# A change to a kernel

A Trainium2 kernel in Tile. Each change is traced through the code before it is run; then its result is given, and at the end why.

## The inputs

From the reference program:

~~~python
D_MODEL = 1024
BATCH = 1
SEQ = 256
DEPTH = 2
GRID_W = 64
CTX_LEN = 256
HEAD_DIM = 64
A_HEADS = 8
A_KV_HEADS = 2
B_HEADS = 8
NB_KH_MAX = 8
NB_KW = 16
C_HEADS = 16
C_KV_HEADS = 2
C_WINDOW = 128
Q_BLOCK = 128
D_FF = 2816
CONV_W = 3
ROPE_THETA = 10000.0
LN_EPS = 1e-5
RMS_EPS = 1e-6
NEG = -1e30
DN_ALPHA = (2 * DEPTH) ** 0.25
DN_BETA = (8 * DEPTH) ** -0.25
N_EVEN = (DEPTH + 1) // 2
N_ODD = DEPTH // 2
A_Q = A_HEADS * HEAD_DIM
A_KV = A_KV_HEADS * HEAD_DIM
B_W = B_HEADS * HEAD_DIM
EVEN_IN = A_Q + 2 * A_KV + 3 * B_W
EVEN_MIX = A_Q + B_W
C_Q = C_HEADS * HEAD_DIM
C_KV = C_KV_HEADS * HEAD_DIM
ODD_IN = C_Q + 2 * C_KV
ODD_MIX = C_Q
CHUNK = 64
EPS = 1e-6
MLA_HEADS = 6
MLA_Q_RANK = 256
MLA_KV_RANK = 128
MLA_NOPE = 64
MLA_ROPE = 32
MLA_V = 64
DIFF_HEADS = 6
DIFF_QK = 32
DIFF_V = 2 * DIFF_QK
CH_HEADS = 4
CH_HD = 64
CH_LEFT = 8
CH_BAND = (CH_LEFT + 1) * CHUNK
REL_MAX = 256
N_REL = REL_MAX + CHUNK
MLA_WIDTH = MLA_HEADS * MLA_V
DIFF_WIDTH = DIFF_HEADS * DIFF_V
def setup_inputs(seed=0):
    out = dict(first_inputs(seed))
    for name, value in second_inputs(seed + 1).items():
        if name != "x":
            out[name + "_2"] = value
    return out
def setup_inputs(seed=0):
    import zlib
    import numpy as np
    out = dict(_drawn_inputs(seed))
    spreads = {}
    factors = {'ev_q_gain': 8.0,
     'ev_k_gain': 8.0,
     'ev_rpb': 8.0,
     'od_sink': 8.0,
     'ffn_conv_b': 6.391,
     'attn_norm_2': 4.201,
     'mla_q_norm_2': 8.0,
     'mla_kv_norm_2': 6.359,
     'diff_norm_2': 32.078,
     'mla_out_norm_2': 23.999,
     'chunk_out_norm_2': 26.579,
     'ffn_norm_2': 7.429,
     'ffn_conv_b_2': 6.984,
     'final_norm_2': 26.992}
    for name, (base, spread) in spreads.items():
        noise = np.random.default_rng([zlib.crc32(name.encode()), seed]).standard_normal(out[name].shape)
        drawn = base * np.exp(spread * noise) if base else spread * noise
        out[name] = __import__('jax').numpy.asarray(drawn.astype(out[name].dtype))
    for name, factor in factors.items():
        out[name] = (out[name] * factor).astype(out[name].dtype)
    return out
~~~

## The kernel

This version passes the check below. Parts that the changes do not touch are left out, as marked.

~~~python
import math
from contextlib import ExitStack
import numpy as np
import concourse.bass as bass
import concourse.tile as tile
from concourse import mybir
from concourse._compat import with_exitstack
F32 = mybir.dt.float32
F32R = mybir.dt.float32r
I32 = mybir.dt.int32
AF = mybir.ActivationFunctionType
ALU = mybir.AluOpType
AX = mybir.AxisListType
P = 128
DM = 1024
KC = 8
DFF = 2816
NFF = 22
ALPHA = 4.0 ** 0.25
# ... lines 20 to 23 left out
    half = 32
# ... lines 25 to 32 left out
    first = np.zeros((128, 416), np.float32)
# ... lines 34 to 53 left out
def kernel_body(ctx: ExitStack, tc: tile.TileContext, I, out, dbg=None):
    nc = tc.nc
    dbg = dbg or {}
    const = ctx.enter_context(tc.tile_pool(name="const", bufs=1))
    stream = ctx.enter_context(tc.tile_pool(name="stream", bufs=1))
    stat = ctx.enter_context(tc.tile_pool(name="stat", bufs=1))
    uid = [0]
    def nm(s):
        uid[0] += 1
        return f"{s}{uid[0]}"
    nwork = {}
    work_pool = [None, None]
    def work_phase(**bufs):
        if work_pool[0] is not None:
            work_pool[0].close()
        nwork.clear()
        nwork.update(bufs)
        work_pool[0] = ExitStack()
        work_pool[1] = work_pool[0].enter_context(tc.tile_pool(name=nm("work"), bufs=1, reuse_waits="tile"))
    def wtile(tag, shape, dt):
        return work_pool[1].tile([P] + list(shape), dt, tag=tag, bufs=nwork[tag], name=nm(tag))
    nbank = {}
    bank_pool = [None, None]
    def psum_phase(**bufs):
# ... lines 78 to 82 left out
        bank_pool[1] = bank_pool[0].enter_context(tc.tile_pool(
            name=nm("psum"), bufs=1, space=bass.MemoryType.PSUM, reuse_waits="tile"))
    ctx.callback(lambda: [p[0].close() for p in (work_pool, bank_pool) if p[0]])
    def bt(shape, dt=F32):
        return wtile("b", shape, dt)
    def mt(shape, dt=F32):
        return wtile("m", shape, dt)
    def sm(shape, dt=F32):
        return wtile("s", shape, dt)
    def at(shape, dt=F32R):
        return stream.tile([P] + list(shape), dt, tag="a", bufs=8, name=nm("a"))
    def xt():
        return stream.tile([P, DM], F32, tag="x", bufs=4, name=nm("x"))
    def st(n):
        return stat.tile([P, n], F32, tag="st", bufs=36, name=nm("st"))
    def pt(tag="t"):
        tag = "acc" if tag == "s" and nbank.get("s") == 0 else tag
        return bank_pool[1].tile([P, 512], F32, tag=tag, bufs=nbank[tag], name=nm("ps_" + tag))
    def attention_banks():
        psum_phase(acc=4, s=0, t=3, o=1)
    def ffn_banks():
        psum_phase(acc=4, t=4)
# ... lines 105 to 111 stand in the diff
        return ct(shape, dt, name, const1)
    DVE, ACT = mybir.EngineType.DVE, mybir.EngineType.Activation
    def ordered(*engines):
        return tc.manual_schedule(engines=set(engines))
    turn = [0]
    def ev(o, i, act=1, dve=1):
        turn[0] += 1
        if turn[0] % (act + dve) < act:
            nc.scalar.copy(o, i)
        else:
            nc.vector.tensor_copy(o, i)
    def TT(o, a, b, op, e=None):
        (e or nc.vector).tensor_tensor(o, a, b, op=op)
    def STT(o, a, s, b, op0, op1):
        nc.vector.scalar_tensor_tensor(o, a, s, b, op0=op0, op1=op1)
    def f(x):
        return x.bitcast(F32)
    def wraw(src, r0, nr, c0, w):
# ... lines 130 to 141 stand in the diff
            self.T, self.npk = T, 512 // T
            self.tiles = [at([self.npk, 2, T]) for _ in range((nkc + self.npk - 1) // self.npk)]
        def hi(self, kc, sl=slice(None)):
            return self.tiles[kc // self.npk][:, kc % self.npk, 0, sl]
        def lo(self, kc, sl=slice(None)):
            return self.tiles[kc // self.npk][:, kc % self.npk, 1, sl]
    def tok(t):
        return slice(t * P, (t + 1) * P)
    def prod_tok(act, nkc, src, c0, w, toks, use):
        per = max(1, min(nkc, 1024 // w))
        while nkc % per:
            per -= 1
        toks = list(toks)
        wts = {}
        for t0 in range(0, len(toks), 2):
            tt = toks[t0:t0 + 2]
            ps = {t: pt("acc") for t in tt}
            for k0 in range(0, nkc, per):
                if t0 == 0:
                    wts[k0] = wload(src, k0 * P, per, c0, w)
                hi, lo = wts[k0]
                prod_part(act, nkc, ps, k0, per, hi, lo, w)
            for t in tt:
                use(t, ps[t])
# ... lines 166 to 183 left out
    perm64 = kfirst[:, 256:384]
    selcol = kfirst[:, 384:416]
    def rsqrt(o, v):
        n = v.shape[-1]
        nc.gpsimd.tensor_tensor(o, v, nhalf if n == 1 else nhalf.to_broadcast([P, n]), op=ALU.pow)
    def tr(o, i, n=P):
        nc.tensor.transpose(o, i, ident[:n, :n])
# ... lines 191 to 196 left out
        src = I["x"] if t < 2 else I["ctx"]
        nc.gpsimd.dma_start(x, src[0, (t % 2) * P:(t % 2 + 1) * P, :])
        xin.append(x)
    cTw = c1([KC, 64], F32, "cTw")
# ... lines 201 to 217 left out
        p_ = pt()
# ... lines 219 to 222 left out
    adab = c1([96], F32, "adab")
    cols(adab, [r128(I["ada_b"], "l (k p) -> (l k) p")], 96)
    lncol = c1([64], F32, "lncol")
# ... lines 226 to 228 left out
    gates = c1([DM], F32, "gates")
    nc.gpsimd.memset(gates, 0.0)
    for l in range(2):
        for gi, kind in enumerate((2, 5)):
            r = 2 * (2 * l + gi)
            nc.gpsimd.dma_start(
                gates[r:r + 2, :], I["ada_b"][l:l + 1, kind * DM:(kind + 1) * DM].to_broadcast([2, DM]))
# ... lines 236 to 269 stand in the diff
        nc.vector.tensor_copy(sel, selcol[:, r:r + 1].to_broadcast([P, P]))
        g = bt([DM])
        for half in range(2):
            p_ = pt()
            nc.tensor.matmul(p_, sel, gates[:, half * 512:half * 512 + 512], start=True, stop=True)
            ev(g[:, half * 512:half * 512 + 512], p_)
        return g
    GB = c1([3, 2, 8, 2], F32, "GB")
    def make_gb(idx, lnrow, l, ks, kb):
        g_, b_ = lngc[:, lnrow, :], lnbc[:, lnrow, :]
        gb = g_.unsqueeze(2).to_broadcast([P, 8, 2])
        bb = b_.unsqueeze(2).to_broadcast([P, 8, 2])
        s1, sh = mcol[:, l, ks], mcol[:, l, kb]
        TT(GB[:, idx, 0], s1, gb, ALU.mult)
        TT(GB[:, idx, 1], s1, bb, ALU.mult)
        TT(GB[:, idx, 1], GB[:, idx, 1], sh, ALU.add)
    def to_actT(dst, pairs, affine, t0=0):
        def split(k2, tf):
            sl = slice(t0, t0 + 256)
            if dst.npk == 2:
                nc.scalar.copy(dst.tiles[k2][:, :, 0, :], tf)
                TT(dst.tiles[k2][:, :, 1, :], tf, f(dst.tiles[k2][:, :, 0, :]), ALU.subtract)
            else:
                for kk in range(2):
                    kc = 2 * k2 + kk
                    nc.scalar.copy(dst.hi(kc, sl), tf[:, kk])
                    TT(dst.lo(kc, sl), tf[:, kk], f(dst.hi(kc, sl)), ALU.subtract)
        last = None
        with ordered(DVE, ACT):
            for k2 in range(4):
                p_ = pt()
                pv = p_.rearrange("p (k t) -> p k t", k=2)
                for kk in range(2):
                    for i, x in enumerate(pairs):
                        kc = 2 * k2 + kk
                        tr(pv[:, kk, i * P:(i + 1) * P], x[:, kc * P:(kc + 1) * P])
                tf = sm([2, 256])
                for kk in range(2):
                    m, a = affine(2 * k2 + kk)
                    if kk == 0:
                        if a is None:
                            nc.scalar.mul(tf[:, kk], pv[:, kk], m)
                        else:
                            nc.scalar.activation(tf[:, kk], pv[:, kk], AF.Identity, bias=a, scale=m)
                    else:
                        if a is None:
                            nc.vector.tensor_scalar(tf[:, kk], pv[:, kk], m, None, op0=ALU.mult)
                        else:
                            nc.vector.tensor_scalar(tf[:, kk], pv[:, kk], m, a, op0=ALU.mult, op1=ALU.add)
                if last:
# ... lines 320 to 328 stand in the diff
                ada_chunk(*fillers.pop(0))
    xT = ActT(8, 512)
    for w in range(2):
        to_actT(xT, xin[2 * w:2 * w + 2],
                lambda kc, w=w: (mcol[:, 0, 1, kc, w:w + 1], mcol[:, 0, 0, kc, w:w + 1]), t0=256 * w)
    maskB = c1([256], F32, "maskB")
    nc.gpsimd.dma_start(maskB, I["k_once"][:, 0:256])
    maskW = c1([2, 256], F32R, "maskW")
    cm = ct([384], F32R, "cm")
    for dst, o, w in ((maskW.rearrange("p b k -> p (b k)"), 256, 512), (cm, 768, 384)):
        r_ = sm([w])
        nc.gpsimd.dma_start(r_, I["k_once"][:, o:o + w])
# ... lines 341 to 346 stand in the diff
        nc.scalar.mul(hi, src, scale)
        STT(lo, src, scale, f(hi), ALU.mult, ALU.subtract)
    def k_split(nh, src, scale):
        d, lo = sm([nh, 128], F32R), sm([nh * 64], F32R)
        nc.scalar.mul(d.rearrange("p h (a d) -> p h a d", a=2), src.unsqueeze(2).to_broadcast([P, nh, 2, 64]), scale)
        STT(lo.rearrange("p (h d) -> p h d", d=64), src, scale, f(d[:, :, 0:64]), ALU.mult, ALU.subtract)
        return d, lo
    def k_transposed(src, nh, kk_dst, klo_dst, scale=1.0):
        d, lo = k_split(nh, src, scale)
        p_ = pt()
        for i in range(nh):
            tr(p_[:, i * P:(i + 1) * P], f(d[:, i, :]))
        pv = p_.rearrange("p (h q) -> p h q", q=P)
        for dst, a, b in kk_dst:
            ev(dst, pv[:, a:b, :])
        p_ = pt()
        for i in range(nh // 2):
            tr(p_[:, i * P:(i + 1) * P], f(lo[:, i * P:(i + 1) * P]))
        ev(klo_dst, p_[:, 0:nh // 2 * P].rearrange("p (h q) -> p h q", q=P))
    def transposes(pd, nk, heads_n):
# ... lines 367 to 369 left out
        for h0 in range(0, heads_n, per):
            hs = list(range(h0, min(heads_n, h0 + per)))
# ... lines 372 to 382 left out
    def pv_pair(ops, col, pts, vs):
        nkb = pts[0].shape[1]
        for kb in range(nkb):
            for s in range(2):
                nc.tensor.matmul(ops[64 * s:64 * s + 64, col:col + P], vs(s, kb), pts[s][:, kb, :],
                                 start=(kb == 0), stop=(kb == nkb - 1))
    def o_to_tok(ops, npair, rs, dst):
        w = npair * P
        u = sm([512])
        ev(u[:, :w], ops[:, :w])
        p_ = pt()
        for i in range(npair):
# ... lines 395 to 412 stand in the diff
    nc.gpsimd.tensor_copy(g10[:, 9, :], g10[:, 8, :])
    def rope(dst, src, nh, t, alloc):
        c = cosT[:, t, :].unsqueeze(1).to_broadcast([P, nh, 64])
        tmp = alloc([nh, 64])
        sv = src.rearrange("p h (a b i) -> p h a b i", a=2, b=2)
        tv = tmp.rearrange("p h (a b i) -> p h a b i", a=2, b=2)
        sn = sinT[:, t, :].rearrange("p (a b i) -> p a b i", a=2, b=2)
        for b in range(2):
            TT(tv[:, :, :, b, :], sv[:, :, :, 1 - b, :],
               sn[:, :, b, :].unsqueeze(1).to_broadcast([P, nh, 2, 16]), ALU.mult, nc.gpsimd if b else nc.vector)
        TT(dst, src, c, ALU.mult)
        TT(dst, dst, tmp, ALU.add)
    W = I["ev_w_in"][0]
    vA = sm([4, 128])
# ... lines 427 to 472 stand in the diff
        rsum = st(2 * n)
# ... lines 474 to 491 stand in the diff
            for i in range(nh):
                j = (i % 2) * per + i // 2
                o = 2 * i0 + i
                nc.scalar.activation(pd[:, i, :], view(i), AF.Exp, bias=nmx[:, j:j + 1], accum_out=rsum[:, o:o + 1])
            pts = transposes(pd, nk, nh)
            for ip in range(per):
                pv_pair(ops, (i0 + ip) * P, pts[2 * ip:2 * ip + 2],
# ... lines 499 to 571 stand in the diff
        return g
    def ln_token(halves, xres, gate):
        tt = bt([DM])
        stats = stat.tile([P, 2, 6], F32, tag="bn", bufs=4, name=nm("bn"))
        for hh in range(2):
            sl = slice(hh * 512, hh * 512 + 512)
            TT(tt[:, sl], halves[hh], gate[:, sl], ALU.mult)
            STT(tt[:, sl], xres[:, sl], ALPHA, tt[:, sl], ALU.mult, ALU.add)
            nc.vector.bn_stats(stats[:, hh, :], tt[:, sl])
        mv = st(2)
        nc.vector.bn_aggr(mv, stats)
        ve = st(1)
        nc.vector.tensor_scalar(ve, mv[:, 1:2], 1e-5, None, op0=ALU.add)
        rs = st(1)
        rsqrt(rs, ve)
        nmr = st(1)
        STT(nmr, mv[:, 0:1], -1.0, rs, ALU.mult, ALU.mult)
        nc.scalar.activation(tt, tt, AF.Identity, bias=nmr, scale=rs)
        return tt
    def ln_res(xh, lg, lb, e=None):
        r = xt()
        e = e or nc.gpsimd
        e.tensor_tensor(r, xh, lg, op=ALU.mult)
        e.tensor_tensor(r, r, lb, op=ALU.add)
        return r
    taps = ct([4, 176], F32, "taps")
    for li, (cw, cb, l) in enumerate((("ffn_conv_w", "ffn_conv_b", 0), ("ffn_conv_w", "ffn_conv_b", 1),
                                      ("ffn_conv_w_2", "ffn_conv_b_2", 0), ("ffn_conv_w_2", "ffn_conv_b_2", 1))):
        wr = r128(I[cw][l], "j (k p) -> (j k) p")
        cols(taps[:, li, 0:128], [wr[0:128, :]], 128)
        cols(taps[:, li, 128:176], [wr[128:132, :], r128(I[cb][l:l + 1], "o (k p) -> (o k) p")], 48)
    def ffn_up(li, T, act, wup, s, causal):
        nseg = T // 256
        npk = 512 // T
        tp = taps[:, li]
        accs = {}
        for nme, base in (("a", 0), ("g", DFF)):
# ... lines 609 to 614 left out
            acc = [sm([512]) for _ in range(2)] if T == 512 else [sm([512])]
            accs[nme] = acc
            for fb in range(2):
                for sg in range(nseg):
                    sl = slice(sg * 256, sg * 256 + 256)
                    for kc in range(8):
                        hi, lo = wt[kc // 4]
# ... lines 622 to 648 left out
    def ffn(li, T, act, wup, wdn, causal, before_last=None, last=None):
# ... lines 650 to 676 left out
        hs = {}
# ... lines 678 to 696 left out
        def down_last(use):
            f0, f1 = parts[-1]
            wts = {(hf, f2): wload(wdn, f2 * P, 2, hf * 512, 512) for hf in range(2) for f2 in range(f0, f1, 2)}
            for pair in ((2, 3), (0, 1)):
                acc = {(t, hf): pt("acc") for t in pair for hf in range(2)}
                for (t, hf), o in acc.items():
                    for ff in range(f0, f1):
                        hi, lo = wts[hf, f0 + (ff - f0) // 2 * 2]
                        k, h = (ff - f0) % 2, hs[ff]
                        nc.tensor.matmul(o, h(0, t), hi[:, k, :], start=(ff == f0), stop=False)
                        nc.tensor.matmul(o, h(0, t), lo[:, k, :], start=False, stop=False)
                        nc.tensor.matmul(o, h(1, t), hi[:, k, :], start=False, stop=(ff == f1 - 1))
                use(pair, acc)
        for ip, (f0, f1) in enumerate(parts):
            for s in range(f0 // 2, f1 // 2):
                hs[2 * s], hs[2 * s + 1] = ffn_up(li, T, act, wup, s, causal)
            if ip == len(parts) - 1:
                down_last(lambda pair, acc: last(ysb, pair, acc))
                break
            down_part(ip)
            for f0_ in range(f0, f1):
                hs.pop(f0_)
# ... lines 719 to 737 stand in the diff
        nc.vector.bn_aggr(mv, bn)
        ve = st(1)
        nc.vector.tensor_scalar(ve, mv[:, 1:2], 1e-5, None, op0=ALU.add)
        rs = st(1)
        rsqrt(rs, ve)
        nmr = st(1)
# ... lines 744 to 761 stand in the diff
    ffn_banks()
    work_phase(wr=4, wh=5, wl=5, b=15, s=8)
    g5 = [bcast_gate(0, 1, w) for w in range(2)]
    x2in = xT
    xT = ActT(8, 512)
    x2 = []
    bns = [stat.tile([P, 2, 6], F32, tag="bn", bufs=4, name=nm("bn")) for _ in range(4)]
    def residual(ysb):
        for t in (2, 3, 0, 1):
            nc.gpsimd.tensor_tensor(ysb[t], ysb[t], g5[t // 2], op=ALU.mult)
            STT(ysb[t], x1[t], ALPHA, ysb[t], ALU.mult, ALU.add)
    def norm_pair(ysb, pair, acc):
        w = pair[0] // 2
        with ordered(DVE):
            for t in pair:
                for hf in range(2):
                    sl = slice(hf * 512, hf * 512 + 512)
# ... lines 779 to 783 left out
        to_actT(xT, [ysb[t] for t in pair],
                lambda kc: (GB[:, 1, 0, kc, w:w + 1], GB[:, 1, 1, kc, w:w + 1]), t0=256 * w)
        if w == 0:
            lg, lb = bcrow(I["ln_g"][0, 1:2, :]), bcrow(I["ln_b"][0, 1:2, :])
# ... lines 788 to 793 left out
    work_phase(wr=4, wh=5, wl=5, b=12, s=9)
# ... lines 795 to 797 left out
    W = I["od_w_in"][0]
    vv = sm([4, 128])
    kk1 = bt([2, 512], F32R)
    klo1 = sm([512], F32R)
    def use_kv(t, p_):
        e1 = sm([2, 64])
        nc.scalar.copy(e1, p_[:, 0:128].rearrange("p (h d) -> p h d", d=64))
        ev(vv[:, t, :], p_[:, 128:256])
        if t < 2:
            r = sm([2, 64])
            rope(r, e1, 2, t, sm)
            e1 = r
        k_transposed(e1, 2, [(kk1[:, :, tok(t)], 0, 2)], klo1[:, tok(t)].unsqueeze(1))
# ... lines 811 to 817 stand in the diff
        qg.append(qs)
        def use(t, p_):
            e1 = sm([8, 64])
            nc.scalar.copy(e1, p_.rearrange("p (h d) -> p h d", d=64))
            r = sm([8, 64])
            rope(r, e1, 8, t, sm)
            sq_ = bt([8, 128], F32R)
            stack_split(sq_, r, 8, 0.125, g == 0)
            for h0 in (0, 4):
                p2 = pt()
# ... lines 828 to 833 left out
    for g in range(2):
        qs = qg[g]
        hs = 64 * g
        for qb in range(2):
            ops = pt("o")
            rsum = st(8)
            for ip in range(4):
                pd = bt([2, 512])
# ... lines 842 to 851 left out
                TT(mx, mx, sk, ALU.max)
                nc.vector.tensor_scalar(nmx, mx, -1.0, None, op0=ALU.mult)
                for s in range(2):
                    nc.scalar.activation(pd[:, s, :], views[s], AF.Exp, bias=nmx[:, s:s + 1],
                                         accum_out=rsum[:, 2 * ip + s:2 * ip + s + 1])
                es = st(2)
                TT(es, sk, nmx, ALU.add)
                nc.scalar.activation(es, es, AF.Exp)
                TT(rsum[:, 2 * ip:2 * ip + 2], rsum[:, 2 * ip:2 * ip + 2], es, ALU.add)
                pts = transposes(pd, 512, 2)
# ... lines 862 to 876 stand in the diff
    for t in range(2):
        ln_finish(tts[t], bns[t])
        x1.append(ln_res(tts[t], lg, lb))
    to_actT(xT, tts, lambda kc: (GB[:, 2, 0, kc, 0:1], GB[:, 2, 1, kc, 0:1]))
    b2 = cl([54], F32, "b2")
# ... lines 882 to 902 left out
    c1 = 6.28125
# ... lines 904 to 937 left out
    for l in range(2):
        STT(nlam[:, l:l + 1], le[:, 2 * l + 1:2 * l + 2], -LI[l], le[:, 2 * l:2 * l + 1], ALU.add, ALU.subtract)
    GB2 = cl([2, 8], F32, "GB2")
    TT(GB2[:, 0], lngc[:, 3, :], b2[:, 0:8], ALU.mult)
    TT(GB2[:, 1], lnbc[:, 3, :], b2[:, 0:8], ALU.mult)
    ffn_banks()
    acc = ffn(1, 256, xT, I["ffn_w_up"][1], I["ffn_w_down"][1], False)
    g5 = bcast_gate(1, 1, 0)
    lg, lb = bcrow(I["ln_g"][1, 1:2, :]), bcrow(I["ln_b"][1, 1:2, :])
    x, xhat = [], []
    with ordered(DVE):
        for t in range(2):
# ... lines 950 to 956 stand in the diff
    to_actT(xT, xhat, lambda kc: (GB2[:, 0, kc:kc + 1], GB2[:, 1, kc:kc + 1]))
    for t in range(2):
        x.append(ln_res(xhat[t], lg, lb, nc.vector if t else nc.gpsimd))
    attention_banks()
    if "x3" in dbg:
        for t in range(2):
            nc.sync.dma_start(dbg["x3"][t], x[t])
    work_pool[0].close()
    work_pool[0] = None
    first.close()
    work_phase(wr=4, wh=5, wl=5, b=13, m=5, s=6)
    def rms_stat(src_list, width):
        n = len(src_list)
        ss = st(n)
# ... lines 971 to 973 left out
        v_ = st(n)
        nc.vector.tensor_scalar(v_, ss, 1.0 / width, 1e-6, op0=ALU.mult, op1=ALU.add)
        rs = st(n)
        rsqrt(rs, v_)
        return rs
    def rms_tok(x_):
        rs = rms_stat([x_], DM)
        o = bt([DM])
        nc.vector.tensor_scalar(o, x_, rs, None, op0=ALU.mult)
# ... lines 983 to 986 left out
        W = I["w_in_2"][l]
# ... lines 988 to 1041 left out
            def hi(self, kc, sl=slice(None)):
                return cqT.hi(2, sl)
            def lo(self, kc, sl=slice(None)):
                return cqT.lo(2, sl)
# ... lines 1046 to 1048 left out
        for half in range(2):
# ... lines 1050 to 1053 left out
        for half in range(2):
# ... lines 1055 to 1069 left out
        for srcs, dst in ((qf, qm), (kf, km)):
# ... lines 1071 to 1081 left out
        for which, dst in ((0, qd), (1, kd)):
# ... lines 1083 to 1121 left out
        ytok = [xt() for _ in range(2)]
# ... lines 1123 to 1222 left out
        for qb in range(2):
            attend_mc(qb, "m", 3, 1)
        project_c()
        for qb in range(2):
            attend_diff(qb)
        for qb in range(2):
# ... lines 1229 to 1232 left out
        yT = ActT(8, 256)
# ... lines 1234 to 1243 left out
        for hf in range(2):
# ... lines 1245 to 1247 left out
        xT = ActT(8, 256)
# ... lines 1249 to 1251 left out
        acc = ffn(2 + l, 256, xT, I["w_ffn_in_2"][l], I["w_ffn_out_2"][l], True)
# ... lines 1253 to 1263 left out
        rs = rms_stat([x[t]], DM)
# ... lines 1265 to 1280 left out
def build(nc, arrays, dbg=None):
    I = {n: nc.dram_tensor(f"in_{n}", a.shape, mybir.dt.from_np(a.dtype), kind="ExternalInput").ap()
# ... lines 1283 to 1295 left out
~~~

## The check

Each version is built for the chip and then run in the instruction-level simulator with its race detector on. The run must end, and the outputs must be finite and agree with the reference within bounds. A version can fail by a data race, a semaphore race, a deadlock, NaN or inf, wrong values, a read of memory that it has not written, or a refusal by the build. The simulator fills memory that was never written with NaN and refuses most reads of bytes that still belong to an earlier tile. Tile gives a tile its slot at its first write; tiles of one tag take their slots in the order in which the code first writes them, while other ready work may be reordered; a deadlock over slots is found when the kernel is built. The race detector takes semaphore waits and drains, with what follows from them, as order. Queue order serves between TensorE's matmuls and transposes, except in the row-tile case below; on another engine it does not order a compute instruction's write after an earlier compute instruction's read, whatever the distance. It also counts as data races, when nothing orders them, two engines on one PSUM bank and 32-partition quadrant, reads included; two matmuls from different row tiles of one tiling mode into one bank and quadrant; and two Pool instructions in which different Q7 cores both read or both write the same 16 partitions, the cores being counted from each operand's start partition. A wait on an engine's compute instruction covers its earlier compute instructions. Most reads of SBUF or PSUM bytes last written under another tensor's name are refused, padding included.

## Change 1, to the kernel above

~~~diff
--- before.py
+++ after.py
@@ -105,7 +105,7 @@
     first = ExitStack()
     const1 = first.enter_context(tc.tile_pool(name="const1", bufs=1))
     attention_banks()
-    work_phase(wr=3, wh=4, wl=4, b=15, m=6, s=8)
+    work_phase(wr=4, wh=4, wl=4, bb=2, bh=2, pd=2, b=12, s=7, xr=2)
     def ct(shape, dt=F32, name="c", pool=None):
         return (pool or const).tile([P] + list(shape), dt, name=name, tag=name)
     def c1(shape, dt=F32, name="c"):
@@ -130,12 +130,14 @@
         raw = wtile("wr", [nr, w], F32)
         nc.sync.dma_start(raw, src[r0:r0 + P * nr, c0:c0 + w].rearrange("(k p) f -> p k f", p=P))
         return raw
+    nload = [0]
     def wload(src, r0, nr, c0, w):
         raw = wraw(src, r0, nr, c0, w)
         hi = wtile("wh", [nr, w], F32R)
         lo = wtile("wl", [nr, w], F32R)
         nc.scalar.copy(hi, raw)
-        TT(lo, raw, f(hi), ALU.subtract)
+        nload[0] += 1
+        TT(lo, raw, f(hi), ALU.subtract, nc.gpsimd if nload[0] % 4 == 0 else None)
         return hi, lo
     class ActT:
         def __init__(self, nkc, T):
@@ -236,34 +238,37 @@
     mcol = c1([2, 4, 8, 2], F32, "mcol")
     KIND = {0: 0, 1: 1, 3: 2, 4: 3}
     def ada_chunk(l, n):
-        kind, half = n // 2, n % 2
+        kind, quarter = n // 4, n % 4
         gi = 2 * l + (0 if kind == 2 else 1) if kind in (2, 5) else 0
         sh = 32 - 2 * gi
+        raws = []
+        for q in range(2):
+            raw = wtile("wa" if "wa" in nwork else "wr", [4, 256], F32)
+            nc.sync.dma_start(raw, I["ada_w"][l, q * 512:q * 512 + 512, n * 256:n * 256 + 256]
+                              .rearrange("(k p) f -> p k f", p=P))
+            raws.append(raw)
         p_ = pt("acc")
-        for q in range(4):
-            raw = wraw(I["ada_w"][l], q * 256, 2, n * 512, 512)
-            for kk in range(2):
-                kc = 2 * q + kk
-                j = kc % 4
-                nc.tensor.matmul(p_[32 * j:32 * j + 32, :], cTw[:, kc, sh:sh + 32], raw[:, kk, :],
-                                 start=(kc < 4), stop=(kc >= 4))
+        for q in range(2):
+            for j in range(4):
+                nc.tensor.matmul(p_[32 * j:32 * j + 32, 0:256], cTw[:, 4 * q + j, sh:sh + 32], raws[q][:, j, :],
+                                 start=(q == 0), stop=(q == 1))
         if kind in (2, 5):
-            g = gates[:, half * 512:half * 512 + 512]
-            TT(g, p_, g, ALU.add)
+            g = gates[:, quarter * 256:quarter * 256 + 256]
+            TT(g, p_[:, 0:256], g, ALU.add)
             return
-        a = sm([512])
-        nc.scalar.copy(a, p_)
+        a = sm([256])
+        nc.scalar.copy(a, p_[:, 0:256])
         p2 = pt()
-        for i in range(4):
+        for i in range(2):
             tr(p2[:, i * P:(i + 1) * P], a[:, i * P:(i + 1) * P])
-        red = st(8)
+        red = st(4)
         nc.vector.tensor_reduce(
             red.rearrange("p (f c) -> p f c", c=2),
-            p2.rearrange("p (f j c) -> p f c j", f=4, j=4)[:, :, 0:2, :], axis=AX.X, op=ALU.add)
-        b0 = 48 * l + kind * 8 + half * 4
-        STT(mcol[:, l, KIND[kind], half * 4:half * 4 + 4, :], red.rearrange("p (f c) -> p f c", c=2),
+            p2[:, 0:256].rearrange("p (f j c) -> p f c j", f=2, j=4)[:, :, 0:2, :], axis=AX.X, op=ALU.add)
+        b0 = 48 * l + kind * 8 + quarter * 2
+        STT(mcol[:, l, KIND[kind], quarter * 2:quarter * 2 + 2, :], red.rearrange("p (f c) -> p f c", c=2),
             1.0 if kind in (1, 4) else 0.0,
-            adab[:, b0:b0 + 4].unsqueeze(2).to_broadcast([P, 4, 2]), ALU.add, ALU.add)
+            adab[:, b0:b0 + 2].unsqueeze(2).to_broadcast([P, 2, 2]), ALU.add, ALU.add)
     def bcast_gate(l, gi, who):
         r = 2 * (2 * l + gi) + who
         sel = sm([P])
@@ -320,9 +325,10 @@
                     split(*last)
                 last = (k2, tf)
             split(*last)
-    for n in range(4):
-        ada_chunk(0, n)
-    fillers = [(0, n) for n in (4, 5, 6, 7, 8, 9, 10, 11)] + [(1, n) for n in range(12)]
+    for quarter in range(4):
+        for kind in range(2):
+            ada_chunk(0, 4 * kind + quarter)
+    fillers = [(0, n) for n in range(8, 24)] + [(1, n) for n in range(24)]
     def filler(n=1):
         for _ in range(n):
             if fillers:
@@ -341,6 +347,8 @@
         nc.scalar.copy(dst, r_)
     ident_r = ct([P], F32R, "ident_r")
     nc.scalar.copy(ident_r, ident)
+    perm64_r = c1([P], F32R, "perm64_r")
+    nc.scalar.copy(perm64_r, perm64)
     def stack_split(stage, src, nh, scale, hi_first):
         o = 0 if hi_first else 64
         hi, lo = stage[:, :, o:o + 64], stage[:, :, 64 - o:128 - o]
@@ -395,18 +403,28 @@
             tr(p_[:, i * P:(i + 1) * P], u[:, i * P:(i + 1) * P])
         TT(dst.rearrange("p (h d) -> p h d", d=64), p_[:, :w].rearrange("p (h d) -> p h d", d=64),
            rs.unsqueeze(2).to_broadcast([P, 2 * npair, 64]), ALU.mult)
-    def o_to_actT(dst, srcs, T):
-        for t, src in enumerate(srcs):
-            for k4 in range(2):
-                p_ = pt()
-                for i in range(4):
-                    tr(p_[:, i * P:(i + 1) * P], src[:, (k4 * 4 + i) * P:(k4 * 4 + i + 1) * P])
-                for i in range(4):
-                    kc = k4 * 4 + i
-                    v = p_[:, i * P:(i + 1) * P]
-                    nc.scalar.copy(dst.hi(kc, tok(t)), v)
-                    TT(dst.lo(kc, tok(t)), v, f(dst.hi(kc, tok(t))), ALU.subtract)
-    g10 = mt([10, 64])
+    class HeadsT:
+        def __init__(self, nt, halves):
+            self.tiles = {(t, hf): new() for t in range(nt) for hf, new in enumerate(halves)}
+        def half(self, t, hf):
+            return self.tiles[t, hf].rearrange("p (k a t) -> p k a t", k=4, a=2)
+        def hi(self, kc, sl):
+            return self.half(sl.start // P, kc // 4)[:, kc % 4, 0, :]
+        def lo(self, kc, sl):
+            return self.half(sl.start // P, kc // 4)[:, kc % 4, 1, :]
+    def o_norm(ops, npair, rs, dst):
+        w = npair * P
+        r = sm([w])
+        nc.vector.tensor_copy(r.rearrange("p (h d) -> p h d", d=64), rs.unsqueeze(2).to_broadcast([P, 2 * npair, 64]))
+        p_ = pt()
+        for i in range(npair):
+            tr(p_[:, i * P:(i + 1) * P], r[:, i * P:(i + 1) * P])
+        u, v = sm([w]), sm([npair, P])
+        nc.scalar.copy(u, p_[:, :w])
+        TT(v, ops[:, :w].rearrange("p (k t) -> p k t", t=P), u.rearrange("p (k t) -> p k t", t=P), ALU.mult)
+        nc.scalar.copy(dst[:, :, 0, :], v)
+        TT(dst[:, :, 1, :], v, f(dst[:, :, 0, :]), ALU.subtract)
+    g10 = c1([10, 64], F32, "g10")
     nc.gpsimd.dma_start(g10[:, 0, :], I["ev_q_gain"].to_broadcast([P, 64]))
     nc.gpsimd.dma_start(g10[:, 8, :], I["ev_k_gain"].to_broadcast([P, 64]))
     nc.gpsimd.tensor_copy(g10[:, 1:8, :], g10[:, 0:1, :].to_broadcast([P, 7, 64]))
@@ -427,46 +445,52 @@
     qA = {(w, g): bt([4, 256], F32R) for w in (1, 0) for g in range(2)}
     kkA = bt([2, 512], F32R)
     kloA = sm([512], F32R)
-    e1s = {}
+    def norm_rope(t, h0, nh, p_):
+        e1 = sm([nh, 64])
+        ev(e1, p_[:, 0:nh * 64].rearrange("p (h d) -> p h d", d=64))
+        sq = sm([nh, 64])
+        nc.scalar.square(sq, e1)
+        ss = st(nh)
+        nc.vector.tensor_reduce(ss, sq, axis=AX.X, op=ALU.add)
+        v_ = st(nh)
+        nc.vector.tensor_scalar(v_, ss, 1.0 / 64, 1e-6, op0=ALU.mult, op1=ALU.add)
+        rs = st(nh)
+        rsqrt(rs, v_)
+        nc.gpsimd.tensor_tensor(e1, e1, g10[:, h0:h0 + nh], op=ALU.mult)
+        TT(e1, e1, rs.unsqueeze(2).to_broadcast([P, nh, 64]), ALU.mult)
+        if t < 2:
+            qn = sm([nh, 64])
+            rope(qn, e1, nh, t, sm)
+            return qn
+        return e1
+    def q_stage(t, qn, heads_):
+        n = len(heads_)
+        sq_ = wtile("pd", [n, 128], F32R)
+        for i0, i1, first in ((0, sum(h < 4 for h, _ in heads_), True), (sum(h < 4 for h, _ in heads_), n, False)):
+            if i0 == i1:
+                continue
+            stack_split(sq_[:, i0:i1], qn[:, i0:i1], i1 - i0, 0.125, first)
+            p_ = pt()
+            for i in range(i0, i1):
+                tr(p_[:, (i - i0) * P:(i - i0 + 1) * P], f(sq_[:, i, :]))
+            a = heads_[i0][0] % 4
+            ev(qA[t // 2, 0 if first else 1][:, a:a + i1 - i0, tok(t % 2)],
+               p_[:, 0:(i1 - i0) * P].rearrange("p (h q) -> p h q", q=P))
     def use_a0(t, p_):
-        e1s[t] = mt([10, 64])
-        ev(e1s[t][:, 0:6, :], p_[:, 0:384].rearrange("p (h d) -> p h d", d=64))
+        qn = norm_rope(t, 0, 6, p_)
+        q_stage(t, qn, [(h, h) for h in range(6)])
     def use_a1(t, p_):
-        ev(e1s[t][:, 6:10, :], p_[:, 0:256].rearrange("p (h d) -> p h d", d=64))
         ev(vA[:, t, :], p_[:, 256:384])
-        stage_a(t, e1s.pop(t))
-    def stage_a(t, e1):
-        sq = mt([10, 64])
-        nc.scalar.square(sq, e1)
-        ss = st(10)
-        nc.vector.tensor_reduce(ss, sq, axis=AX.X, op=ALU.add)
-        v_ = st(10)
-        nc.vector.tensor_scalar(v_, ss, 1.0 / 64, 1e-6, op0=ALU.mult, op1=ALU.add)
-        rs = st(10)
-        rsqrt(rs, v_)
-        nc.gpsimd.tensor_tensor(e1, e1, g10, op=ALU.mult)
-        TT(e1, e1, rs.unsqueeze(2).to_broadcast([P, 10, 64]), ALU.mult)
-        qn = e1
-        if t < 2:
-            qn = mt([10, 64])
-            rope(qn, e1, 10, t, mt)
-        sq_ = bt([8, 128], F32R)
-        stack_split(sq_[:, 0:4], qn[:, 0:4], 4, 0.125, True)
-        stack_split(sq_[:, 4:8], qn[:, 4:8], 4, 0.125, False)
-        for h0 in (0, 4):
-            p_ = pt()
-            for i in range(4):
-                tr(p_[:, i * P:(i + 1) * P], f(sq_[:, h0 + i, :]))
-            ev(qA[t // 2, h0 // 4][:, :, tok(t % 2)], p_.rearrange("p (h q) -> p h q", h=4))
-        k_transposed(qn[:, 8:10], 2, [(kkA[:, :, tok(t)], 0, 2)], kloA[:, tok(t)].unsqueeze(1))
+        qn = norm_rope(t, 6, 4, p_)
+        q_stage(t, qn, [(6, 0), (7, 1)])
+        k_transposed(qn[:, 2:4], 2, [(kkA[:, :, tok(t)], 0, 2)], kloA[:, tok(t)].unsqueeze(1))
     prod_tok(xT, 8, W, 0, 384, (2, 3, 0, 1), use_a0)
     filler()
     prod_tok(xT, 8, W, 384, 384, (2, 3, 0, 1), use_a1)
     filler()
-    ytok = [xt() for _ in range(4)]
-    def attn_l0(qb, pairs, q_of, kk_of, klo_of, v_of, dst, bias=None):
-        lat = qb < 2
-        nk, k0 = (512, 0) if lat else (256, 256)
+    yT = HeadsT(4, [lambda: stream.tile([P, DM], F32R, tag="x", bufs=4, name=nm("y")), lambda: at([DM])])
+    def attn_l0(qb, pairs, score, v_of, dst):
+        nk, k0 = (512, 0) if qb < 2 else (256, 256)
         per = 512 // nk
         n = len(pairs)
         ops = pt("o")
@@ -474,18 +498,12 @@
         for i0 in range(0, n, per):
             hs_ = [h for pr in pairs[i0:i0 + per] for h in pr]
             nh = len(hs_)
-            pd = bt([nh, nk])
+            pd = wtile("pd", [nh, nk], F32)
             nmx = st(nh)
             banks = [pt("s"), pt("s")]
             view = lambda i: banks[i % 2][:, (i // 2) * nk:(i // 2) * nk + nk]
             for i, h in enumerate(hs_):
-                q, hs = q_of(h)
-                v = view(i)
-                nc.tensor.matmul(v, q, kk_of(h)[:, k0:k0 + nk], start=True, stop=False)
-                nc.tensor.matmul(v, q[hs:hs + 64], klo_of(h)[hs:hs + 64, k0:k0 + nk],
-                                 start=False, stop=(bias is None or not lat))
-                if bias is not None and lat:
-                    nc.tensor.matmul(v[:, 0:256], perm64, bias(h), start=False, stop=True)
+                score(h, view(i), slice(k0, k0 + nk))
             for i in range(2):
                 nc.vector.tensor_reduce(nmx[:, i * per:(i + 1) * per], banks[i].rearrange("p (h k) -> p h k", h=per),
                                         axis=AX.X, op=ALU.max, negate=True)
@@ -499,73 +517,73 @@
                         lambda s, kb: v_of(hs_[2 * ip + s], k0 // P + kb))
         rs = st(2 * n)
         nc.vector.reciprocal(rs, rsum)
-        o_to_tok(ops, n, rs, dst)
+        o_norm(ops, n, rs, dst)
     def project_b(g):
-        qs, ks = {w: bt([4, 256], F32R) for w in (1, 0)}, [bt([2, 512], F32R) for _ in range(2)]
-        kl = bt([2, 512], F32R)
+        qk = []
+        for kind in range(2):
+            wts = [wload(W, k * 512, 4, 768 + 512 * kind + 256 * g, 256) for k in range(2)]
+            for pr in range(2):
+                p_ = pt("acc")
+                for kc in range(8):
+                    hi, lo = (w[:, kc % 4, pr * P:(pr + 1) * P] for w in wts[kc // 4])
+                    nc.tensor.matmul(p_, hi, xT.hi(kc), start=(kc == 0), stop=False)
+                    nc.tensor.matmul(p_, hi, xT.lo(kc), start=False, stop=False)
+                    nc.tensor.matmul(p_, lo, xT.hi(kc), start=False, stop=(kc == 7))
+                d = bt([2, 512], F32R)
+                sc = 1.0 if kind else 0.125
+                nc.scalar.mul(d[:, 0, :], p_, sc)
+                STT(d[:, 1, :], p_, sc, f(d[:, 0, :]), ALU.mult, ALU.subtract)
+                qk.append(d)
         v = bt([4, 256])
-        def use_q(t, p_):
-            src = p_[:, 0:256].rearrange("p (h d) -> p h d", d=64)
-            stg = sm([4, 128], F32R)
-            sv = stg.rearrange("p (a b) x -> p a b x", b=2)
-            s4 = src.rearrange("p (a b) d -> p a b d", b=2)
-            stack_split(sv[:, :, 0], s4[:, :, 0], 2, 0.125, True)
-            stack_split(sv[:, :, 1], s4[:, :, 1], 2, 0.125, False)
-            p2 = pt()
-            for i in range(4):
-                tr(p2[:, i * P:(i + 1) * P], f(stg[:, i, :]))
-            ev(qs[t // 2][:, :, tok(t % 2)], p2.rearrange("p (h q) -> p h q", h=4))
-        def use_k(t, p_):
-            k_transposed(p_[:, 0:256].rearrange("p (h d) -> p h d", d=64), 4,
-                         [(ks[i][:, :, tok(t)], 2 * i, 2 * i + 2) for i in range(2)], kl[:, :, tok(t)])
-        def use_v(t, p_):
-            ev(v[:, t, :], p_[:, 0:256])
-        for kind, use in ((0, use_q), (1, use_k), (2, use_v)):
-            prod_tok(xT, 8, W, 768 + 512 * kind + 256 * g, 256, (2, 3, 0, 1), use)
-            filler()
-        return qs, ks, kl, v
-    def attend_b(g, qs, ks, kl, v, fill):
-        for qb in (2, 3, 0, 1):
-            bb = None
-            if qb < 2:
-                bb = bt([4, 256])
-                for ql in range(2):
-                    for h in range(4):
-                        qr = 2 * qb + ql
-                        base = I["ev_rpb"][0, 4 * g + h]
-                        src = bass.AP(base.tensor, base.offset + (7 - qr) * 31 - 48, [[1, 64], [31, 4], [1, 64]])
-                        nc.gpsimd.dma_start(
-                            bb[64 * ql:64 * ql + 64, h, :].rearrange("p (a b) -> p a b", a=4), src)
-                nc.gpsimd.tensor_tensor(bb, bb, maskB.unsqueeze(1).to_broadcast([P, 4, 256]), op=ALU.add)
-            attn_l0(qb, [(0, 1), (2, 3)],
-                    lambda h: (qs[qb // 2][:, h, tok(qb % 2)], 64 * (h % 2)),
-                    lambda h: ks[h // 2][:, h % 2, :],
-                    lambda h: kl[:, h // 2, :],
-                    lambda h, kb: v[:, kb, h * 64:h * 64 + 64],
-                    ytok[qb][:, 512 + 256 * g:768 + 256 * g],
-                    bias=(lambda h: bb[:, h, :]) if bb is not None else None)
-            filler(fill)
+        prod_tok(xT, 8, W, 1792 + 256 * g, 256, (2, 3, 0, 1), lambda t, p_: ev(v[:, t, :], p_[:, 0:256]))
+        return qk[0:2], qk[2:4], v
+    def load_bias(g, qb, pr):
+        bb = wtile("bb", [2, 256], F32)
+        for ql in range(2):
+            for h in range(2):
+                base = I["ev_rpb"][0, 4 * g + 2 * pr + h]
+                src = bass.AP(base.tensor, base.offset + (7 - 2 * qb - ql) * 31 - 48, [[1, 64], [31, 4], [1, 64]])
+                nc.gpsimd.dma_start(bb[64 * ql:64 * ql + 64, h, :].rearrange("p (a b) -> p a b", a=4), src)
+        nc.gpsimd.tensor_tensor(bb, bb, maskB.unsqueeze(1).to_broadcast([P, 2, 256]), op=ALU.add)
+        d = wtile("bh", [2, 2, 256], F32R)
+        nc.scalar.copy(d[:, 0], bb)
+        nc.gpsimd.tensor_tensor(d[:, 1], bb, f(d[:, 0]), op=ALU.subtract)
+        return d
+    def attend_a(qb):
+        def score(h, o, ks):
+            q, hs, k = qA[qb // 2, h // 4][:, h % 4, tok(qb % 2)], 64 * (h // 4), h // 4
+            nc.tensor.matmul(o, q, kkA[:, k, ks], start=True, stop=False)
+            nc.tensor.matmul(o, q[hs:hs + 64], kloA[hs:hs + 64, ks], start=False, stop=True)
+        attn_l0(qb, [(0, 1), (2, 3), (4, 5), (6, 7)], score,
+                lambda h, kb: vA[:, kb, (h // 4) * 64:(h // 4) * 64 + 64], yT.half(qb, 0))
+    def attend_b(qb, g, qs, ks_, v):
+        bias = {pr: load_bias(g, qb, pr) for pr in range(2)} if qb < 2 else None
+        def score(h, o, ks):
+            pr, hs = h // 2, 64 * (h % 2)
+            q, k = qs[pr][hs:hs + 64, :, tok(qb)], ks_[pr][hs:hs + 64, :, ks]
+            nc.tensor.matmul(o, q[:, 0, :], k[:, 0, :], start=True, stop=False)
+            nc.tensor.matmul(o, q[:, 0, :], k[:, 1, :], start=False, stop=False)
+            nc.tensor.matmul(o, q[:, 1, :], k[:, 0, :], start=False, stop=bias is None)
+            if bias:
+                nc.tensor.matmul(o[:, 0:256], perm64_r, bias[pr][:, 0, h % 2, :], start=False, stop=False)
+                nc.tensor.matmul(o[:, 0:256], perm64_r, bias[pr][:, 1, h % 2, :], start=False, stop=True)
+        attn_l0(qb, [(0, 1), (2, 3)], score, lambda h, kb: v[:, kb, h * 64:h * 64 + 64],
+                yT.half(qb, 1)[:, 2 * g:2 * g + 2])
     b0 = project_b(0)
-    for qb in (2, 3, 0, 1):
-        attn_l0(qb, [(0, 1), (2, 3), (4, 5), (6, 7)],
-                lambda h: (qA[qb // 2, h // 4][:, h % 4, tok(qb % 2)], 64 * (h // 4)),
-                lambda h: kkA[:, h // 4, :],
-                lambda h: kloA,
-                lambda h, kb: vA[:, kb, (h // 4) * 64:(h // 4) * 64 + 64],
-                ytok[qb][:, 0:512])
-        filler(1)
-    attend_b(0, *b0, 1)
+    filler(4)
+    for qb in (2, 3):
+        attend_a(qb)
     b1 = project_b(1)
-    attend_b(1, *b1, 1)
-    filler(99)
+    filler(8)
+    for qb in (0, 1):
+        attend_a(qb)
+    for g, b in ((0, b0), (1, b1)):
+        for qb in (2, 3):
+            attend_b(qb, g, *b)
+    for g, b in ((0, b0), (1, b1)):
+        for qb in (0, 1):
+            attend_b(qb, g, *b)
     make_gb(0, 0, 0, 3, 2)
-    make_gb(1, 1, 1, 1, 0)
-    make_gb(2, 2, 1, 3, 2)
-    if "ytok" in dbg:
-        for t in range(4):
-            nc.sync.dma_start(dbg["ytok"][t], ytok[t])
-    yT = ActT(8, 512)
-    o_to_actT(yT, ytok, 512)
     def bcrow(a):
         g = bt([DM])
         nc.gpsimd.dma_start(g, a.to_broadcast([P, DM]))
@@ -719,19 +737,18 @@
             if ip == len(parts) - 2:
                 before_last(ysb)
     g2 = [bcast_gate(0, 0, w) for w in range(2)]
-    xres = []
-    for t in range(4):
-        x = bt([DM])
+    def x_half(t, hf):
+        x = wtile("xr", [512], F32)
         src = I["x"] if t < 2 else I["ctx"]
-        nc.gpsimd.dma_start(x, src[0, (t % 2) * P:(t % 2 + 1) * P, :])
-        xres.append(x)
+        nc.gpsimd.dma_start(x, src[0, (t % 2) * P:(t % 2 + 1) * P, hf * 512:hf * 512 + 512])
+        return x
     Wo = I["ev_w_out"][0]
     tts = [bt([DM]) for _ in range(4)]
     bns = [stat.tile([P, 2, 6], F32, tag="bn", bufs=4, name=nm("bn")) for _ in range(4)]
     def ln_half(tt, bn, src, hf, gate, x):
         sl = slice(hf * 512, hf * 512 + 512)
         TT(tt[:, sl], src, gate[:, sl], ALU.mult)
-        STT(tt[:, sl], x[:, sl], ALPHA, tt[:, sl], ALU.mult, ALU.add)
+        STT(tt[:, sl], x, ALPHA, tt[:, sl], ALU.mult, ALU.add)
         nc.vector.bn_stats(bn[:, hf, :], tt[:, sl])
     def ln_finish(tt, bn):
         mv = st(2)
@@ -744,18 +761,23 @@
         STT(nmr, mv[:, 0:1], -1.0, rs, ALU.mult, ALU.mult)
         nc.scalar.activation(tt[:, 0:512], tt[:, 0:512], AF.Identity, bias=nmr, scale=rs)
         nc.vector.tensor_scalar(tt[:, 512:1024], tt[:, 512:1024], rs, nmr, op0=ALU.mult, op1=ALU.add)
-    for hf in range(2):
-        prod_tok(yT, 8, Wo, hf * 512, 512, range(4),
-                 lambda t, p_: ln_half(tts[t], bns[t], p_, hf, g2[t // 2], xres[t]))
+    xT = ActT(8, 512)
+    x1 = {}
+    for w in (1, 0):
+        pair = (2 * w, 2 * w + 1)
+        for hf in range(2):
+            prod_tok(yT, 8, Wo, hf * 512, 512, pair,
+                     lambda t, p_: ln_half(tts[t], bns[t], p_, hf, g2[t // 2], x_half(t, hf)))
+        for t in pair:
+            ln_finish(tts[t], bns[t])
+        to_actT(xT, [tts[t] for t in pair],
+                lambda kc: (GB[:, 0, 0, kc, w:w + 1], GB[:, 0, 1, kc, w:w + 1]), t0=256 * w)
+    filler(99)
+    make_gb(1, 1, 1, 1, 0)
+    make_gb(2, 2, 1, 3, 2)
     lg, lb = bcrow(I["ln_g"][0, 0:1, :]), bcrow(I["ln_b"][0, 0:1, :])
-    xT = ActT(8, 512)
-    x1 = []
-    for w in range(2):
-        for t in (2 * w, 2 * w + 1):
-            ln_finish(tts[t], bns[t])
-            x1.append(ln_res(tts[t], lg, lb))
-        to_actT(xT, tts[2 * w:2 * w + 2],
-                lambda kc, w=w: (GB[:, 0, 0, kc, w:w + 1], GB[:, 0, 1, kc, w:w + 1]), t0=256 * w)
+    for t in (2, 3, 0, 1):
+        x1[t] = ln_res(tts[t], lg, lb)
     if "x1" in dbg:
         for t in range(4):
             nc.sync.dma_start(dbg["x1"][t], x1[t])
@@ -811,7 +833,7 @@
     prod_tok(xT, 8, W, 1024, 256, (2, 3, 0, 1), use_kv)
     sinkb = c1([16], F32, "sinkb")
     nc.gpsimd.dma_start(sinkb, I["od_sink"].to_broadcast([P, 16]))
-    ytok = [bt([DM]) for _ in range(2)]
+    yT = HeadsT(2, [lambda: at([DM])] * 2)
     qg = []
     def project_q(g):
         qs = [bt([4, 256], F32R) for _ in range(2)]
@@ -862,15 +884,13 @@
                 pv_pair(ops, ip * P, pts, lambda s, kb: vv[:, kb, g * 64:g * 64 + 64])
             rs = st(8)
             nc.vector.reciprocal(rs, rsum)
-            o_to_tok(ops, 4, rs, ytok[qb][:, g * 512:g * 512 + 512])
-    yT = ActT(8, 256)
-    o_to_actT(yT, ytok, 256)
+            o_norm(ops, 4, rs, yT.half(qb, g))
     g2 = bcast_gate(1, 0, 0)
     tts = [bt([DM]) for _ in range(2)]
     bns = [stat.tile([P, 2, 6], F32, tag="bn", bufs=4, name=nm("bn")) for _ in range(2)]
     for hf in range(2):
         prod_tok(yT, 8, I["od_w_out"][0], hf * 512, 512, range(2),
-                 lambda t, p_: ln_half(tts[t], bns[t], p_, hf, g2, x2[t]))
+                 lambda t, p_: ln_half(tts[t], bns[t], p_, hf, g2, x2[t][:, hf * 512:hf * 512 + 512]))
     lg, lb = bcrow(I["ln_g"][1, 0:1, :]), bcrow(I["ln_b"][1, 0:1, :])
     xT = ActT(8, 256)
     x1 = []
@@ -950,7 +970,7 @@
             tt = bt([DM])
             bn = stat.tile([P, 2, 6], F32, tag="bn", bufs=4, name=nm("bn"))
             for hf in range(2):
-                ln_half(tt, bn, acc[t, hf], hf, g5, x1[t])
+                ln_half(tt, bn, acc[t, hf], hf, g5, x1[t][:, hf * 512:hf * 512 + 512])
             ln_finish(tt, bn)
             xhat.append(tt)
     xT = ActT(8, 256)
~~~

### Trace

1. Hunks in order.
 - `work_phase`: tags wr 4, wh 4, wl 4, new `bb`, `bh`, `pd`, `xr` at 2 each; `b` goes 15 to 12, `s` 8 to 7, `m` is dropped.
 - `wload`: every fourth subtraction moves to Pool.
 - `ada_chunk`: 256-column chunks, two raws, `p_[:, 0:256]`, `red = st(4)`.
 - Fillers: 8 up-front chunks, then 16 + 24.
 - `perm64_r`: an F32R copy in const1.
 - `HeadsT`, `o_norm`: replace `o_to_actT`; `g10` moves to c1.
 - Stage A: `norm_rope`, `q_stage` with `pd` tiles.
 - `attn_l0`: takes a `score` function; `pd` from its own tag.
 - `project_b`: transposed q and k in four `bt([2, 512], F32R)`, plus `v = bt([4, 256])`. The loops over qb and g are reordered.
 - Output projection: per pair (1, 0), `x_half`, a new `xT`, x1 as a dict.
 - Odd layer: `HeadsT(2, ...)`, sliced residuals.

2. `ada_chunk`. Chunk n covers columns n*256; `kind = n // 4` and `quarter = n % 4` agree with 1024 columns per kind. Rows q*512 + k*128 give kc = 4q + j, matching `cTw[:, 4 * q + j, ...]`. Each column strip j gets start at q=0 and stop at q=1, in separate quadrants, so no start clears another group. `b0 = 48 * l + kind * 8 + quarter * 2` addresses 2 columns of adab. For n=23, kind is 5 and quarter 3: gates columns 768 to 1023. The 8 initial chunks cover kinds 0 and 1, and the fillers start at 8. Indices close.

3. `wload` on Pool. Are its operands legal? `raw`, `hi` and `lo` are all SBUF, and the Trainium skill's PSUM page only bars Pool from PSUM. Closed by `wtile` being an SBUF pool.

4. Scores in `attend_b`. Do two row tiles meet in one bank? `hs = 64 * (h % 2)` and `banks[i % 2]`: heads 0 and 2 use rows 0 to 63 and bank 0; heads 1 and 3 use rows 64 to 127 and bank 1. With nk=256, head 2 starts in bank 0 after head 0's group has finished; `first_mm` clears bits and not data. The bias matmuls are 128 rows, a different tiling mode, into columns 0:256 with `start=False` after the bits are set. Closed by the parity.

5. `o_norm`. `r` holds rs per head over 64 columns; its transpose puts head and dim on partitions, matching `ops[:, i*P...]`. The multiply reads one PSUM operand (`ops`) and one SBUF operand (`u`), as the Trainium skill's PSUM page requires of VectorE. `yT.half(qb, 0)` is [P,4,2,128] for 4 pairs; `[:, 2 * g:2 * g + 2]` takes 2 pairs. Shapes close, and kc order is A heads in 0 to 3, B in 4 to 7.

6. `pd` with two slots: `q_stage` tiles are [n,128], at most 6*128 = 768 floats; the attention's are at most 1024 floats. Each is consumed by its transposes before the third is written, and nothing later holds one back. Closed.

7. Slots of `b`. Do 12 suffice? The long-lived tiles in write order:
 - qA: 4 tiles, (1,0), (1,1), (0,0), (0,1).
 - `kkA`: 1, making 5.
 - `project_b(0)`: q 2, k 2, v 1, making 10. All five are read only by `attend_b`, near the end.
 - `attend_a(2)` and `attend_a(3)` read `qA[qb // 2, ...]`, so the pair w=1; afterwards those two are free, leaving 8.
 - `project_b(1)`: four `d` tiles make 12; then its `v` is the 13th.
 
 What frees a slot for that `v`? qA[0,*] and `kkA` are last read by `attend_a(0)` and `attend_a(1)`; everything in b0 by `attend_b`. All of these come later in the code. Any `b` tile that the left-out `transposes` takes would only add to the count.

8. Can `attend_a(0)` and `attend_a(1)` run before that `v` is written? They need score banks: `banks = [pt("s"), pt("s")]`. `pt` has `tag = "acc" if tag == "s" and nbank.get("s") == 0`, and `attention_banks` sets `psum_phase(acc=4, s=0, t=3, o=1)`. Scores therefore draw on the same four `acc` banks as the projections.

9. State of `acc` at that point. `prod_tok(xT, 8, W, 1792 + 256 * g, 256, (2, 3, 0, 1), lambda t, p_: ev(v[:, t, :], p_[:, 0:256]))` allocates `ps` for tokens 2 and 3, then for 0 and 1: four `acc` tiles. Each is released only by its `ev`, and every `ev` writes `v`, which has no slot. So all four banks can be filled and none returned. Next in code order on `acc` come the eight `ada_chunk` tiles of `filler(8)`, then `attend_a(0)`'s, two in each pass of its loop. Tiles of one tag are first written in code order, so the scores cannot take a bank ahead of v's four.

10. The cycle: `ev` into b1's `v` waits for a `b` slot; the slot waits for `attend_a(0)` and `attend_a(1)` (or later readers); these wait for an `acc` bank; the banks wait for the `ev`. Could reordering avoid it? Only a different order within `acc` or `b` would, and both are fixed. The removed code had 15 `b` slots, so this pressure is new with `b=12` and the early `project_b(1)`.

11. Remaining places, briefly. `yT` holds 4 `a` tiles while the new `xT` needs 8 of the 8: with w=1 done, 6 slots are free and xT tiles 6 and 7 wait for the w=0 product. That work does not read `xT`, so whether it can go ahead depends on what `manual_schedule` does with later ACT work, which is not printed. In the odd layer 4 + 4 `a` tiles fit. `x_half` with two `xr` slots is consumed in order.

12. Weighing: steps 7 to 10 give a closed wait cycle on every schedule that keeps tag order, found when slots are assigned; step 11 is only possible. Arithmetic and operand checks found nothing. The forecast is a slot deadlock reported during the build.

Verdict before the run: it deadlocks (chance of passing: 7 in 100).

### Result

The version deadlocked.

~~~text
DeadlockException: Deadlock detected!
Tile xr710_3120 (needed by I-3121, InstDMACopy from kernel.py::743) is waiting for a slot of tag 'xr' of pool 'work2' (bufs=2); all of that tag's slots are held by xr694_3036, xr695_3041.
Tile bb586_2654 (needed by I-2655, InstDMACopy from kernel.py::546) is waiting for a slot of tag 'bb' of pool 'work2' (bufs=2); all of that tag's slots are held by bb559_2541, bb561_2550.
Tile bh560_2547 (needed by I-2548, InstTensorCopy from kernel.py::549) is waiting for a slot of tag 'bh' of pool 'work2' (bufs=2); all of that tag's slots are held by bh533_2434, bh535_2443.
Tile wr364_1774 (needed by I-1775, InstDMACopy from kernel.py::247) is waiting for a slot of tag 'wr' of pool 'work2' (bufs=4); all of that tag's slots are held by wr352_1732, wr353_1734, wr358_1753, wr359_1755.
Tile b341_1615 (needed by I-1678, InstTensorCopy from kernel.py::122) is waiting for a slot of tag 'b' of pool 'work2' (bufs=12); all of that tag's slots are held by b233_999, b235_1027, b243_1067, b245_1095, b246_1098, b328_1516, b330_1544, b338_1584, b340_1612, b92_418, b93_419, b94_420.
Tile ps_acc354_1736 (needed by I-1737, InstMatmult from kernel.py::253) is waiting for a slot of tag 'acc' of pool 'psum1' (bufs=4); all of that tag's slots are held by ps_acc342_1616, ps_acc343_1617, ps_acc350_1680, ps_acc351_1681.
If the tiles on a line above must be live at the same time, raise bufs= for their tag or give some of them another tag.
  line 1313, in kernel: build(nc, arrays)
  line 1306, in build: with tile.TileContext(nc, schedule_with_timeline_sim=True) as tc:
~~~

## Trying a fix

Steps 7 to 10 found this: `b341`, the second `project_b`'s `v`, waits while qA/kkA `b92` to `b94`, five first-projection tiles and `b328` to `b340` hold all 12. Both remaining `attend_a` calls must precede `project_b(1)`. Step 11's `a` demand is likewise put behind both products here.

~~~diff
--- before.py
+++ after.py
@@ -574,8 +574,8 @@
     for qb in (2, 3):
         attend_a(qb)
-    b1 = project_b(1)
     filler(8)
     for qb in (0, 1):
         attend_a(qb)
+    b1 = project_b(1)
     for g, b in ((0, b0), (1, b1)):
         for qb in (2, 3):
@@ -771,5 +771,6 @@
         for t in pair:
             ln_finish(tts[t], bns[t])
-        to_actT(xT, [tts[t] for t in pair],
+    for w in (1, 0):
+        to_actT(xT, [tts[t] for t in (2 * w, 2 * w + 1)],
                 lambda kc: (GB[:, 0, 0, kc, w:w + 1], GB[:, 0, 1, kc, w:w + 1]), t0=256 * w)
     filler(99)
~~~

With both `attend_a` calls first, only five `b` tiles of the first projection remain, so the second projection brings the known count to ten of 12. With both output products first, all four `yT` tiles of tag `a` are released before `xT` needs eight. No pool grows. A tile in left-out `transposes` may raise a count, and the deadlock may have hidden a race or wrong values in the new score and normalisation code. Passing is more likely than not. Chance of passing: 72 in 100.

The patched version passed the check.

The run confirms that the patched version passes; it was not run on a chip. The patch cures the deadlock by moving `b1 = project_b(1)` behind `attend_a(0)` and `attend_a(1)`, and gives up that projection's place before those two calls; it still stands before every `attend_b`. The "must precede" of the try was too strong: the cycle needs to be opened, and this order is one way to do it. The patched run holds both the first hunk and the second, which puts both output products before `to_actT`, so it does not prove the need for the second. A separate tag for `v` is another place to mend, if the space allows; whether the remaining `b` slots would serve `attend_a` depends on the left-out lines of `transposes`.

## Why change 1 failed

The deciding rule is the check's stated one: tiles of one tag are first written in code order, so later work that would free a slot cannot go ahead if it needs a tile of a tag on which an earlier first write is still blocked, or whose slots the blocked work holds. Here `attend_a(0)` and `attend_a(1)` would free a `b` slot for `v`, but they need `acc` banks, and the four products that wait to be copied into `v` hold all four. Before the change, tag `b` had 15 slots, and `project_b(1)` stood after all four A attentions and after `attend_b(0, *b0, 1)`, so the first projection's tiles and the A tiles were released by work written earlier.

On a chip. The build stops while the instructions are being ordered, so no program exists and nothing reaches a chip.

The trace in hindsight. Steps 7 to 10 decided it, and they hold.

Step 11 left a doubt over the new `xT` and its slots of tag `a`. The message lists no tile of tag `a`, but that work comes after the blocked attention. The patched version rewrote the loop there, so its pass does not settle the doubt either. It rested on the unprinted behaviour of `manual_schedule`. Step 7's remark on `transposes` concerned left-out lines, but the count did not need it.

To carry over. When a change cuts a tag's slots, or moves work that takes them ahead of the readers that free them, count the live tiles of that tag at each first write. Where the slots run out, check whether the readers that would free one need a slot or bank of any tag that the blocked work holds or must take first.
